# A change to a kernel

A Trainium2 kernel in Tile. Each change is traced through the code before it is run; then its result is given, and at the end why.

## The reference

~~~python
import jax, jax.numpy as jnp
from jax import lax
import numpy as np
D_MODEL = 2048
BATCH = 1
SEQ = 512
DEPTH = 1
CHUNK = 64
PLE_DIM = 256
EPS = 1e-6
ATT_HEAD_DIM = 64
ATT_WIDTH = D_MODEL // 2
ATT_HEADS = ATT_WIDTH // ATT_HEAD_DIM
BAND_CHUNKS = 9
MAX_REL_DIST = 256
GLA_HEADS = 4
GLA_WIDTH = D_MODEL // 2
GLA_DV = GLA_WIDTH // GLA_HEADS
GLA_KEY_WIDTH = GLA_WIDTH // 2
GLA_DK = GLA_KEY_WIDTH // GLA_HEADS
GLA_GATE_RANK = 16
GLA_GATE_TAU = 16.0
MIX_WIDTH = ATT_WIDTH + GLA_WIDTH
IN_SPLITS = (ATT_WIDTH, ATT_WIDTH, ATT_WIDTH,
             GLA_KEY_WIDTH, GLA_KEY_WIDTH,
             GLA_WIDTH, GLA_WIDTH,
             GLA_GATE_RANK)
IN_PROJ_WIDTH = sum(IN_SPLITS)
D_FF = 5632
CONV_WIDTH = 3
kernel_name = "hybrid_chunked_attn_gla_convffn_ple"
def rms_norm(x, w):
    xf = x.astype(jnp.float32)
    y = xf * lax.rsqrt(jnp.mean(xf * xf, axis=-1, keepdims=True) + EPS)
    return (y * w.astype(jnp.float32)).astype(x.dtype)
def split_cols(t, sizes):
    idx = [int(v) for v in np.cumsum(sizes)[:-1]]
    return jnp.split(t, idx, axis=-1)
def rel_pos_bias(table):
    q_idx = jnp.arange(CHUNK) + (BAND_CHUNKS - 1) * CHUNK
    k_idx = jnp.arange(BAND_CHUNKS * CHUNK)
    dist = jnp.clip(q_idx[:, None] - k_idx[None, :], -MAX_REL_DIST, MAX_REL_DIST) + MAX_REL_DIST
    return table[:, dist]
def chunked_band_attention(q, k, v, bias_table):
    B, T, H, hd = q.shape
    nc = T // CHUNK
    pad = (BAND_CHUNKS - 1) * CHUNK
    band = BAND_CHUNKS * CHUNK
    k_pad = jnp.pad(k, ((0, 0), (pad, 0), (0, 0), (0, 0)))
    v_pad = jnp.pad(v, ((0, 0), (pad, 0), (0, 0), (0, 0)))
    bias = rel_pos_bias(bias_table).astype(jnp.float32)[None]
    key_off = jnp.arange(band) - pad
    q_chunks = q.reshape(B, nc, CHUNK, H, hd).transpose(1, 0, 2, 3, 4)
    scale = hd ** -0.5
    neg = jnp.finfo(jnp.float32).min
    def one_chunk(args):
        c, qc = args
        start = c * CHUNK
        kb = lax.dynamic_slice_in_dim(k_pad, start, band, axis=1)
        vb = lax.dynamic_slice_in_dim(v_pad, start, band, axis=1)
        s = jnp.einsum('bqhd,bkhd->bhqk', qc, kb).astype(jnp.float32) * scale + bias
        valid = (start + key_off) >= 0
        s = jnp.where(valid[None, None, None, :], s, neg)
        pr = jax.nn.softmax(s, axis=-1).astype(vb.dtype)
        return jnp.einsum('bhqk,bkhd->bqhd', pr, vb)
    out = lax.map(one_chunk, (jnp.arange(nc), q_chunks))
    return out.transpose(1, 0, 2, 3, 4).reshape(B, T, H * hd)
def gated_linear_attention(q, k, v, log_a):
    B, T, H, dk = q.shape
    dv = v.shape[-1]
    nc = T // CHUNK
    def to_chunks(t):
        return t.reshape(B, nc, CHUNK, H, t.shape[-1]).transpose(0, 1, 3, 2, 4).astype(jnp.float32)
    qc = to_chunks(q) * (dk ** -0.5)
    kc = to_chunks(k)
    vc = to_chunks(v)
    b = jnp.cumsum(to_chunks(log_a), axis=3)
    b_last = b[:, :, :, -1:, :]
    q_dec = qc * jnp.exp(b)
    k_inv = kc * jnp.exp(-b)
    k_to_end = kc * jnp.exp(b_last - b)
    causal = jnp.tril(jnp.ones((CHUNK, CHUNK), dtype=bool))
    attn = jnp.where(causal, jnp.einsum('bnhid,bnhjd->bnhij', q_dec, k_inv), 0.0)
    o_intra = jnp.einsum('bnhij,bnhjv->bnhiv', attn, vc)
    chunk_update = jnp.einsum('bnhjd,bnhjv->bnhdv', k_to_end, vc)
    chunk_decay = jnp.exp(b_last[:, :, :, 0, :])
    def step(S, xs):
        upd, dec = xs
        return dec[..., None] * S + upd, S
    S0 = jnp.zeros((B, H, dk, dv), jnp.float32)
    _, S_prev = lax.scan(step, S0, (chunk_update.transpose(1, 0, 2, 3, 4),
                                    chunk_decay.transpose(1, 0, 2, 3)))
    S_prev = S_prev.transpose(1, 0, 2, 3, 4)
    o_inter = jnp.einsum('bnhid,bnhdv->bnhiv', q_dec, S_prev)
    o = o_intra + o_inter
    return o.transpose(0, 1, 3, 2, 4).reshape(B, T, H, dv)
def causal_depthwise_conv(u, w, bias):
    T = u.shape[1]
    up = jnp.pad(u, ((0, 0), (CONV_WIDTH - 1, 0), (0, 0)))
    y = bias
    for tap in range(CONV_WIDTH):
        y = y + up[:, tap:tap + T] * w[tap]
    return y
def setup_inputs(seed: int = 0) -> dict:
    key = jax.random.key(seed)
    ks = jax.random.split(key, 20)
    f32 = jnp.float32
    def nrm(k, shape, scale):
        return jax.random.normal(k, shape, f32) * scale
    def gain(k, shape):
        return 1.0 + 0.05 * jax.random.normal(k, shape, f32)
    return {
        "x": nrm(ks[0], (BATCH, SEQ, D_MODEL), 1.0),
        "p": nrm(ks[1], (DEPTH, BATCH, SEQ, PLE_DIM), 1.0),
        "norm_mix_w": gain(ks[2], (DEPTH, D_MODEL)),
        "w_in": nrm(ks[3], (DEPTH, D_MODEL, IN_PROJ_WIDTH), D_MODEL ** -0.5),
        "att_rel_bias": nrm(ks[4], (DEPTH, ATT_HEADS, 2 * MAX_REL_DIST + 1), 0.3),
        "w_gla_gate_up": nrm(ks[5], (DEPTH, GLA_GATE_RANK, GLA_KEY_WIDTH), GLA_GATE_RANK ** -0.5),
        "b_gla_gate": nrm(ks[6], (DEPTH, GLA_KEY_WIDTH), 0.5),
        "gla_norm_w": gain(ks[7], (DEPTH, GLA_DV)),
        "w_out": nrm(ks[8], (DEPTH, MIX_WIDTH, D_MODEL), MIX_WIDTH ** -0.5),
        "norm_ffn_w": gain(ks[9], (DEPTH, D_MODEL)),
        "w_ffn_up": nrm(ks[10], (DEPTH, D_MODEL, 2 * D_FF), D_MODEL ** -0.5),
        "w_ffn_conv": nrm(ks[11], (DEPTH, CONV_WIDTH, 2 * D_FF), CONV_WIDTH ** -0.5),
        "b_ffn_conv": nrm(ks[12], (DEPTH, 2 * D_FF), 0.02),
        "w_ffn_down": nrm(ks[13], (DEPTH, D_FF, D_MODEL), D_FF ** -0.5),
        "norm_ple_w": gain(ks[14], (DEPTH, D_MODEL)),
        "w_ple_gate": nrm(ks[15], (DEPTH, D_MODEL, D_MODEL), D_MODEL ** -0.5),
        "w_ple_proj": nrm(ks[16], (DEPTH, PLE_DIM, D_MODEL), PLE_DIM ** -0.5),
        "final_norm_w": gain(ks[17], (D_MODEL,)),
    }
def reference(x, p, norm_mix_w, w_in, att_rel_bias, w_gla_gate_up, b_gla_gate, gla_norm_w,
              w_out, norm_ffn_w, w_ffn_up, w_ffn_conv, b_ffn_conv, w_ffn_down,
              norm_ple_w, w_ple_gate, w_ple_proj, final_norm_w):
    B, T, _ = x.shape
    for i in range(DEPTH):
        h = rms_norm(x, norm_mix_w[i])
        proj = h @ w_in[i]
        q_a, k_a, v_a, q_g, k_g, v_g, r_g, gate_lr = split_cols(proj, IN_SPLITS)
        hs_a = (B, T, ATT_HEADS, ATT_HEAD_DIM)
        y_a = chunked_band_attention(q_a.reshape(hs_a), k_a.reshape(hs_a), v_a.reshape(hs_a),
                                     att_rel_bias[i])
        gate_logit = (gate_lr @ w_gla_gate_up[i] + b_gla_gate[i]).astype(jnp.float32)
        log_a = (jax.nn.log_sigmoid(gate_logit) / GLA_GATE_TAU).reshape(B, T, GLA_HEADS, GLA_DK)
        o_g = gated_linear_attention(q_g.reshape(B, T, GLA_HEADS, GLA_DK),
                                     k_g.reshape(B, T, GLA_HEADS, GLA_DK),
                                     v_g.reshape(B, T, GLA_HEADS, GLA_DV), log_a)
        o_g = rms_norm(o_g.astype(x.dtype), gla_norm_w[i]).reshape(B, T, GLA_WIDTH)
        y_g = o_g * jax.nn.silu(r_g)
        x = x + jnp.concatenate([y_a, y_g], axis=-1) @ w_out[i]
        h = rms_norm(x, norm_ffn_w[i])
        u = causal_depthwise_conv(h @ w_ffn_up[i], w_ffn_conv[i], b_ffn_conv[i])
        u_gate, u_val = jnp.split(u, 2, axis=-1)
        x = x + (jax.nn.gelu(u_gate) * u_val) @ w_ffn_down[i]
        h = rms_norm(x, norm_ple_w[i])
        g = jax.nn.sigmoid(h @ w_ple_gate[i])
        x = x + g * (p[i] @ w_ple_proj[i])
    return rms_norm(x, final_norm_w)
_drawn_inputs = setup_inputs
def setup_inputs(seed=0):
    import zlib
    import numpy as np
    out = dict(_drawn_inputs(seed))
    spreads = {}
    factors = {'gla_norm_w': 2.707, 'b_ffn_conv': 4.21, 'norm_ple_w': 21.289, 'att_rel_bias': 3.219}
    for name, (base, spread) in spreads.items():
        noise = np.random.default_rng([zlib.crc32(name.encode()), seed]).standard_normal(out[name].shape)
        drawn = base * np.exp(spread * noise) if base else spread * noise
        out[name] = __import__('jax').numpy.asarray(drawn.astype(out[name].dtype))
    for name, factor in factors.items():
        out[name] = (out[name] * factor).astype(out[name].dtype)
    return out
~~~

## The kernel

This version passes the check below. Parts that the changes do not touch are left out, as marked.

~~~python
from contextlib import ExitStack
import concourse.bass as bass
import concourse.tile as tile
from concourse import mybir
from concourse.masks import make_identity
from concourse._compat import with_exitstack
F32 = mybir.dt.float32
F32R = mybir.dt.float32r
I32 = mybir.dt.int32
AF = mybir.ActivationFunctionType
ALU = mybir.AluOpType
P = 128
T = 512
D = 2048
KD = D // P
CHUNK = 64
NCH = T // CHUNK
TT = T // P
EPS = 1e-6
DFF = 5632
FB = DFF // P
# ... lines 22 to 24 left out
OPS = ("R11", "R21", "R22", "N1", "T3", "N2", "T4")
PRODUCTS = {"P1": ("L11", "R11", "A"), "P2": ("L12", "R21", "B"), "P6": ("S2", "N2", "A"), "P5": ("S1", "N1", "C"),
            "P7": ("S3", "T3", "A"), "P3": ("S4", "R22", "C"), "P4": ("L22", "T4", "A")}
PLAIN = ("P1", "P2", "P6", "P5", "P7", "P3", "P4")
HALVES = ("P1", "P2", "P6", "P7", "P4", "P5", "P3")
# ... lines 30 to 34 left out
def encoder_block(ctx: ExitStack, tc: tile.TileContext, A, out):
    nc = tc.nc
    PSUM = bass.MemoryType.PSUM
    cp = ctx.enter_context(tc.tile_pool(name="const", bufs=1))
    tp = ctx.enter_context(tc.tile_pool(name="tmp", bufs=2))
    pg = ctx.enter_context(tc.tile_pool(name="pages", bufs=1))
    dp = ctx.enter_context(tc.tile_pool(name="dram", bufs=1, space=bass.MemoryType.DRAM))
    hctx = ExitStack()
    hp = hctx.enter_context(tc.tile_pool(name="h", bufs=1))
# ... lines 44 to 49 stand in the diff
    nc.gpsimd.memset(ones, 1.0)
    epst = cp.tile([P, 1], F32, name="epst")
    nc.gpsimd.memset(epst, EPS)
    warm = cp.tile([P, 1], F32, name="warm")
    nc.scalar.activation(warm, ones[:, 0:1], AF.Copy)
    pw = pa.tile([P, T], F32, tag="aux", name="pw")
    for _ in range(11):
        nc.tensor.matmul(pw[:, :P], ones, ones, start=True, stop=True)
    acc = cp.tile([P, T], F32, name="acc")
    rb = cp.tile([P, T], F32, name="rb")
    rtok = cp.tile([P, TT], F32, name="rtok")
    cw = cp.tile([P, 2 * FB, 4], F32, name="cw")
    counts = {}
    def page(ring, name, dt=F32, shape=(P, 1024)):
        tags = RINGS[ring]
        i = counts.get(ring, 0)
        counts[ring] = i + 1
        tag = tags[i % len(tags)]
        return page_pool(tag).tile(list(shape), dt, tag=tag, name=name)
# ... lines 69 to 76 left out
    def wtile(src, name, parts=1, between=None):
        n = src.shape[1]
        raw = page("wr", name + "_r")
        hi, lo = page("wh", name + "_h", F32R), page("wl", name + "_l", F32R)
# ... lines 81 to 93 left out
    def proj(po, srcs, acts, name, order=None):
        nk = len(acts)
        order = list(order or range(nk))
        per = 8
        tiles = {}
        for i, kt in enumerate(order):
            h = kt // per
            if h not in tiles:
                tiles[h] = srcs[h] if isinstance(srcs[h], tuple) else wtile(srcs[h], f"{name}_{h}")
            hi, lo = tiles[h]
            o = (kt % per) * P
            mm3(po, hi[:, o:o + P], lo[:, o:o + P], acts[kt], i == 0, i == nk - 1)
    def split(dst, src):
        nc.scalar.activation(dst[:, 0, :], src, AF.Copy)
        nc.vector.tensor_tensor(dst[:, 1, :], src, dst[:, 0, :].bitcast(F32), ALU.subtract)
    def split_scaled(dst, src, col):
        nc.scalar.activation(dst[:, 0, :], src, AF.Copy, scale=col)
# ... lines 111 to 121 stand in the diff
        for t in range(nt):
            for i, sumsq in enumerate(parts):
                nc.tensor.matmul(ms[:, t:t + 1], sumsq[:, t * P:(t + 1) * P], ones[:, 0:1],
                                 start=i == 0, stop=i == len(parts) - 1)
        w = tp.tile([P, 3 * TT], F32, tag="tok", name="tok")
        a, y, t = w[:, 0:nt], w[:, TT:TT + nt], w[:, 2 * TT:2 * TT + nt]
        nc.vector.tensor_scalar(a, ms[:, 0:nt], 1.0 / n, EPS, ALU.mult, ALU.add)
        nc.scalar.activation(y, a, AF.Sqrt)
        nc.vector.reciprocal(y, y)
        nc.vector.tensor_tensor(t, y, y, ALU.mult)
        nc.vector.scalar_tensor_tensor(t, t, -0.5, a, ALU.mult, ALU.mult)
        nc.vector.scalar_tensor_tensor(dst, t, 1.5, y, ALU.add, ALU.mult)
    def rstd_bc(rt):
        nt = rt.shape[1]
        dg = tp.tile([P, T], F32, tag="dg", name="dg", bufs=1)
        for t in range(nt):
            nc.vector.tensor_scalar(dg[:, t * P:(t + 1) * P], ident, rt[:, t:t + 1], None, ALU.mult)
        pb = psum_aux("pb")[:, :nt * P]
        nc.tensor.matmul(pb, ones, dg[:, :nt * P], start=True, stop=True)
        return pb
# ... lines 142 to 156 stand in the diff
    def xslot(i, name):
        return pairs[i % 8][:, i // 8, :]
    cols = cp.tile([P, 4 * KD + 6], F32, name="cols")
    nmix, nffn, nple, nfin = (cols[:, i * KD:(i + 1) * KD] for i in range(4))
    bgate = cols[:, 4 * KD:4 * KD + 4]
    gnw = cols[:, 4 * KD + 4:4 * KD + 6]
    h1 = []
    def load_input(kt):
        if kt == 0:
            nc.sync.dma_start(cols, A["cols"])
        xt = xslot(kt, f"x0_{kt}")
        nc.sync.dma_start(xt, A["x"][kt])
        h = slot(kt, f"h1_{kt}")
        split_scaled(h, xt, nmix[:, kt:kt + 1])
        h1.append(h)
        return xt
    def vproj(src, V, start=False):
        for c in range(2):
            ps = [psum_mm(f"v{c}_{t}") for t in range(TT)]
            for kp in range(KD // 2):
                first = start and c == 0
                xs = []
                if first and kp > 0:
                    xs.append(load_input(2 * kp))
                hi, lo = wtile(src[c, kp], f"wv{c}_{kp}", 2 if first and kp < 2 else 1,
# ... lines 182 to 206 left out
        r = tp.tile([P, T], F32, tag="sq", name="r")
# ... lines 208 to 210 left out
    with ExitStack() as mix:
# ... lines 212 to 341 left out
                        s3 = tp.tile([P, T], F32, tag="sq", name="s3")
# ... lines 343 to 360 left out
        with ExitStack() as actx:
# ... lines 362 to 410 left out
            def att_transpose(probs):
                PT = []
# ... lines 413 to 436 left out
            for b in range(9):
# ... lines 438 to 441 left out
                if b > 0:
                    PT = att_transpose(probs)
# ... lines 444 to 451 left out
    late.append(ctx.enter_context(tc.tile_pool(name="late", bufs=1, side="right", reuse_waits="tile")))
    xa = ctx.enter_context(tc.tile_pool(name="xa", bufs=1, side="right", reuse_waits="tile"))
    def scratch(name, shape):
        return dp.tile(list(shape), F32, name=name)
    def operand_scratch(name, kb):
        n = (min(4, kb), kb - 4)
# ... lines 458 to 478 stand in the diff
    for b in range(4):
        mix_pair(b)
    for j in range(4, 8):
# ... lines 482 to 498 stand in the diff
        for i in range(0, 4, 2):
            o = xtile(("R22", "T4")[i // 2], 0, "pp", F32)[:, 0, :].rearrange("p (s t) -> p s t", s=2)
            for s in range(2):
                m = 4 * m4 + i + s
                pp = psum_mm("pp")
                for k in range(2):
# ... lines 505 to 511 stand in the diff
    def aux_bank(name):
        nbank[0] += 1
# ... lines 514 to 629 stand in the diff
        for k in range(kb):
# ... lines 631 to 657 stand in the diff
    gd = [operand_scratch(f"g{i}", n // 2) for i, n in enumerate(CHUNKS)]
    x3d = scratch("x3d", (8, P, 2, T))
    def load_x(src, unit):
        unit.xs = page("c", "xs").rearrange("p (s t) -> p s t", s=2)
        nc.sync.dma_start(unit.xs, src[unit.u])
    def squares(t, first):
# ... lines 664 to 759 stand in the diff
        for k in range(n // 2):
            for second in range(2):
                f = f0 + k + second * n // 2
                order.append(f)
# ... lines 764 to 770 stand in the diff
    mids = streams[1:3] + [scratch("x2d_", (8, P, 2, T)), streams[3]]
# ... lines 772 to 799 stand in the diff
            m = 2 * i + j
# ... lines 801 to 867 stand in the diff
    import numpy as np
    k, m = w.shape
    return np.ascontiguousarray(w.reshape(k // 1024, 8, P, m // P, P).transpose(3, 0, 2, 1, 4).reshape(m // P, k // 1024, P, 1024))
def _vblocks(w):
    import numpy as np
    return np.ascontiguousarray(w.reshape(KD // 2, 2, P, 2, T).transpose(3, 0, 2, 1, 4).reshape(2, KD // 2, P, 1024))
def _layout(x, p, norm_mix_w, w_in, att_rel_bias, w_gla_gate_up, b_gla_gate, gla_norm_w,
            w_out, norm_ffn_w, w_ffn_up, w_ffn_conv, b_ffn_conv, w_ffn_down,
            norm_ple_w, w_ple_gate, w_ple_proj, final_norm_w):
# ... lines 877 to 897 left out
    for ci, n in enumerate(CHUNKS):
# ... lines 899 to 910 left out
    A = {}
    for n, a in arrays.items():
        A[n] = nc.dram_tensor("in_" + n, a.shape, mybir.dt.from_np(a.dtype), kind="ExternalInput").ap()
# ... lines 914 to 919 left out
~~~

## The check

Each version is built for the chip and then run in the instruction-level simulator with its race detector on. The run must end, and the outputs must be finite and agree with the reference within bounds. A version can fail by a data race, a semaphore race, a deadlock, NaN or inf, wrong values, a read of memory that it has not written, or a refusal by the build. The simulator fills memory that was never written with NaN and refuses most reads of bytes that still belong to an earlier tile. Tile gives a tile its slot at its first write; tiles of one tag take their slots in the order in which the code first writes them, while other ready work may be reordered; a deadlock over slots is found when the kernel is built. The race detector takes semaphore waits and drains, with what follows from them, as order. Queue order serves between TensorE's matmuls and transposes, except in the row-tile case below; on another engine it does not order a compute instruction's write after an earlier compute instruction's read, whatever the distance. It also counts as data races, when nothing orders them, two engines on one PSUM bank and 32-partition quadrant, reads included; two matmuls from different row tiles of one tiling mode into one bank and quadrant; and two Pool instructions in which different Q7 cores both read or both write the same 16 partitions, the cores being counted from each operand's start partition. A wait on an engine's compute instruction covers its earlier compute instructions. Most reads of SBUF or PSUM bytes last written under another tensor's name are refused, padding included.

## Change 1, to the kernel above

~~~diff
--- before.py
+++ after.py
@@ -44,6 +44,18 @@
     pctx = ExitStack()
     pm = pctx.enter_context(tc.tile_pool(name="pm", bufs=4, space=PSUM))
     pa = pctx.enter_context(tc.tile_pool(name="pa", bufs=4, space=PSUM))
+    class InOrder:
+        def __init__(self, engine):
+            self.engine, self.on = engine, False
+        def __getattr__(self, name):
+            f = getattr(self.engine, name)
+            def call(*args, **kw):
+                ins = f(*args, **kw)
+                if self.on:
+                    tc.keep_in_program_order(ins)
+                return ins
+            return call
+    vec, act, ten = InOrder(nc.vector), InOrder(nc.scalar), InOrder(nc.tensor)
     ident = cp.tile([P, P], F32, name="ident")
     make_identity(nc, ident)
     ones = cp.tile([P, P], F32, name="ones")
@@ -111,11 +123,11 @@
         nc.vector.scalar_tensor_tensor(dst[:, 1, :], src, col, dst[:, 0, :].bitcast(F32), ALU.mult, ALU.subtract)
     def sq_acc(src, first, cl=slice(0, T)):
         if first:
-            nc.scalar.activation(acc[:, cl], src, AF.Square)
+            act.activation(acc[:, cl], src, AF.Square)
         else:
             s = tp.tile([P, T], F32, tag="sq", name="sq")[:, cl]
-            nc.scalar.activation(s, src, AF.Square)
-            nc.vector.tensor_tensor(acc[:, cl], acc[:, cl], s, ALU.add)
+            act.activation(s, src, AF.Square)
+            vec.tensor_tensor(acc[:, cl], acc[:, cl], s, ALU.add)
     def rstd_tok(parts, n, dst):
         nt = parts[0].shape[1] // P
         ms = psum_aux("ms")
@@ -142,15 +154,15 @@
     def rstd_wide(sumsq, n, dst):
         c = sumsq.shape[1]
         ms = psum_aux("msw")[:, :c]
-        nc.tensor.matmul(ms, ones, sumsq, start=True, stop=True)
-        nc.scalar.activation(dst, ms, AF.Ln, scale=1.0 / n, bias=epst)
+        ten.matmul(ms, ones, sumsq, start=True, stop=True)
+        act.activation(dst, ms, AF.Ln, scale=1.0 / n, bias=epst)
         a = tp.tile([P, T], F32, tag="nwa", name="nwa", bufs=1)[:, :c]
         t = tp.tile([P, T], F32, tag="dg", name="nwt", bufs=1)[:, :c]
-        nc.vector.tensor_scalar(a, ms, 1.0 / n, EPS, ALU.mult, ALU.add)
-        nc.scalar.activation(dst, dst, AF.Exp, scale=-0.5)
-        nc.vector.tensor_tensor(t, dst, dst, ALU.mult)
-        nc.vector.scalar_tensor_tensor(t, t, -0.5, a, ALU.mult, ALU.mult)
-        nc.vector.scalar_tensor_tensor(dst, t, 1.5, dst, ALU.add, ALU.mult)
+        vec.tensor_scalar(a, ms, 1.0 / n, EPS, ALU.mult, ALU.add)
+        act.activation(dst, dst, AF.Exp, scale=-0.5)
+        vec.tensor_tensor(t, dst, dst, ALU.mult)
+        vec.scalar_tensor_tensor(t, t, -0.5, a, ALU.mult, ALU.mult)
+        vec.scalar_tensor_tensor(dst, t, 1.5, dst, ALU.add, ALU.mult)
     def slot(i, name, dt=F32R):
         return hp.tile([P, 2, T], dt, tag=f"h{i}", name=name)
     pairs = [pg.tile([P, 2, T], F32, tag=t, name=f"pair_{t}") for t in PAIR_TAGS]
@@ -458,21 +470,31 @@
         return {(op, g): dp.tile([P, n[g] * 256], F32, name=f"{name}_{op}{g}") for op in OPS for g in range(2)}
     def store_operand(xd, op, k, src):
         c = k % 4 * 256
-        nc.gpsimd.dma_start(xd[op, k // 4][:, c:c + 256], src)
+        nc.sync.dma_start(xd[op, k // 4][:, c:c + 256], src)
     def store_pair(xd, k, a, b, parts=None):
         t = page("x", "tp").rearrange("p (o t) -> p o t", o=4)
         a0, a1, b0, b1 = a[:, 0:256], a[:, 256:512], b[:, 0:256], b[:, 256:512]
         store_operand(xd, "R11", k, a0)
         store_operand(xd, "R21", k, b0)
         store_operand(xd, "R22", k, b1)
-        nc.vector.tensor_tensor(t[:, 0, :], a0, a1, ALU.subtract)
+        vec.tensor_tensor(t[:, 0, :], a0, a1, ALU.subtract)
         store_operand(xd, "N1", k, t[:, 0, :])
-        nc.vector.tensor_tensor(t[:, 1, :], b1, a1, ALU.subtract)
+        vec.tensor_tensor(t[:, 1, :], b1, a1, ALU.subtract)
         store_operand(xd, "T3", k, t[:, 1, :])
-        nc.vector.scalar_tensor_tensor(t[:, 2, :], t[:, 0, :], -1.0, b1, ALU.mult, ALU.subtract)
+        vec.scalar_tensor_tensor(t[:, 2, :], t[:, 0, :], -1.0, b1, ALU.mult, ALU.subtract)
         store_operand(xd, "N2", k, t[:, 2, :])
-        nc.vector.scalar_tensor_tensor(t[:, 3, :], t[:, 2, :], -1.0, b0, ALU.mult, ALU.subtract)
+        vec.scalar_tensor_tensor(t[:, 3, :], t[:, 2, :], -1.0, b0, ALU.mult, ALU.subtract)
         store_operand(xd, "T4", k, t[:, 3, :])
+    X_TAGS = [(op, g) for op in ("R11", "R21", "N2", "N1", "T3", "R22", "T4") for g in range(2)]
+    xb = []
+    def xtile(op, g, name, dt=F32R):
+        pool = xa if X_TAGS.index((op, g)) < 6 else xb[0]
+        return pool.tile([P, 2, 1024], dt, tag=f"{op}{g}", name=name)
+    pt = page("x", "pT").rearrange("p (k t) -> p k t", k=2)
+    nc.sync.dma_start(pt, A["p"].rearrange("k p t -> p k t"))
+    ps_ = xtile("N2", 1, "ps").rearrange("p h (k t) -> p k h t", k=2)
+    for k in range(2):
+        split(ps_[:, k], pt[:, k, :])
     mixd = operand_scratch("mix", 8)
     def mix_pair(b):
         store_pair(mixd, b, pairs[b][:, 0, :], pairs[b][:, 1, :])
@@ -482,17 +504,10 @@
         gate_block(j)
         mix_pair(j)
     hctx.close()
-    xb = ctx.enter_context(tc.tile_pool(name="xb", bufs=1, reuse_waits="tile"))
-    X_TAGS = [(op, g) for op in ("R11", "R21", "N2", "N1", "T3", "R22", "T4") for g in range(2)]
-    def xtile(op, g, name, dt=F32R):
-        pool = xa if X_TAGS.index((op, g)) < 6 else xb
-        return pool.tile([P, 2, 1024], dt, tag=f"{op}{g}", name=name)
+    xb.append(ctx.enter_context(tc.tile_pool(name="xb", bufs=1, reuse_waits="tile")))
+    pad = xb[0].tile([P, 8], F32, tag="pad", name="pad")
+    nc.gpsimd.memset(pad, 0.0)
     nc.sync.dma_start(cw, A["conv"])
-    pt = xtile("R22", 1, "pT", F32)[:, 0, :].rearrange("p (k t) -> p k t", k=2)
-    nc.sync.dma_start(pt, A["p"].rearrange("k p t -> p k t"))
-    ps_ = xtile("T4", 1, "ps").rearrange("p h (k t) -> p k h t", k=2)
-    for k in range(2):
-        split(ps_[:, k], pt[:, k, :])
     ppd = scratch("ppd", (8, 2, P, T))
     for m4 in range(4):
         hi, lo = wtile(A["w_ple_proj"][m4], f"wpp{m4}")
@@ -505,7 +520,7 @@
                     c0 = ((i + s) * 2 + k) * P
                     mm3(pp, hi[:, c0:c0 + P], lo[:, c0:c0 + P], ps_[:, k], k == 0, k == 1)
                 nc.scalar.activation(o[:, s, :], pp, AF.Copy)
-                nc.gpsimd.dma_start(ppd[m % 8, m // 8], o[:, s, :])
+                nc.sync.dma_start(ppd[m % 8, m // 8], o[:, s, :])
     pctx.close()
     pp_ = ctx.enter_context(tc.tile_pool(name="banks", bufs=1, space=PSUM, reuse_waits="tile"))
     nbank = [0]
@@ -514,116 +529,134 @@
         return pp_.tile([P, T], F32, tag=f"b{6 + nbank[0] % 2}", name=name)
     aux[0] = aux_bank
     class Stage:
-        def __init__(self, name, units, kb, xd, weights, after, last=PLAIN, begin=None, chained=False,
-                     dma_sums=False):
+        def __init__(self, name, units, kb, xd, weights, after, sums, edge, last=PLAIN, begin=None, chained=False):
             self.name, self.kb, self.xd, self.weights, self.after = name, kb, xd, weights, after
-            self.begin = begin or (lambda u: None)
-            self.chained, self.dma_sums, self.tail, self.quarter = chained, dma_sums, None, None
+            self.begin = begin
+            self.chained, self.tail, self.quarter = chained, None, None
             self.n = (4, kb - 4 - chained)
             self.x = {}
-            self.units = [Unit(self, u, last if i == len(units) - 1 else PLAIN)
+            n = len(units)
+            self.units = [Unit(self, u, last if i == n - 1 else PLAIN, edge if i in (0, n - 1) else sums)
                           for i, u in enumerate(units)]
             self.units[-1].last = True
             self.units[0].first = True
-        def prepare(self, op, g):
+        def load(self, op, g):
             w = self.n[g] * 256
             t = xtile(op, g, f"{self.name}_{op}{g}")
             self.x[op, g] = t
+            nc.sync.dma_start(t[:, 1, :w].bitcast(F32), self.xd[op, g][:, :w])
+        def split(self, op, g):
+            w = self.n[g] * 256
+            t = self.x[op, g]
             raw = t[:, 1, :w]
-            nc.sync.dma_start(raw.bitcast(F32), self.xd[op, g][:, :w])
-            nc.scalar.activation(t[:, 0, :w], raw.bitcast(F32), AF.Copy)
-            nc.vector.tensor_tensor(raw, raw.bitcast(F32), t[:, 0, :w].bitcast(F32), ALU.subtract)
-        def prepare_last(self, op):
-            t, c, src = self.x[op, 1], slice(768, 1024), self.tail[op]
-            nc.scalar.activation(t[:, 0, c], src, AF.Copy)
-            nc.vector.tensor_tensor(t[:, 1, c], src, t[:, 0, c].bitcast(F32), ALU.subtract)
+            act.activation(t[:, 0, :w], raw.bitcast(F32), AF.Copy)
+            vec.tensor_tensor(raw, raw.bitcast(F32), t[:, 0, :w].bitcast(F32), ALU.subtract)
+            if self.chained and g == 1:
+                c, src = slice(768, 1024), self.tail[op]
+                act.activation(t[:, 0, c], src, AF.Copy)
+                vec.tensor_tensor(t[:, 1, c], src, t[:, 0, c].bitcast(F32), ALU.subtract)
+    LOADS = {"dma": ("L11", "L12", "S1", "S3", "L22"), "dve": ("L11", "L12", "L21", "L22"),
+             "s3": ("L11", "L12", "L21", "L22")}
     class Unit:
-        def __init__(self, stage, u, order):
-            self.stage, self.u, self.order = stage, u, order
+        def __init__(self, stage, u, order, sums):
+            self.stage, self.u, self.order, self.sums = stage, u, order, sums
             self.first = self.last = False
-            self.w = {}
-            if stage.dma_sums:
-                self.raw = ("L11", "L12", "S1", "S2", "S3", "S4", "L22")
-                self.uses = dict(L11=2, L12=2, S1=2, S2=2, S3=1, S4=1, L22=1)
+            self.w, self.tag = {}, {}
+            if sums == "dma":
+                self.uses = dict(L11=2, L12=2, S1=2, S2=2, S3=1, L22=1)
+                self.made = {"S2", "S4"}
+                self.owed = 1
             else:
-                self.raw = ("L11", "L12", "S2", "S1", "L21", "S4", "L22")
-                self.uses = dict(L11=3, L12=2, S1=2, S2=2, L21=2, S4=1, L22=2)
-            self.summed = False
+                self.uses = dict(L11=3, L12=2, S1=2, S2=2, L21=2, L22=2)
+                self.made = {"S1", "S2", "S3", "S4"}
+                self.owed = 2
             self.parts = dict(C11=2, C12=2, C22=2, C21=1)
+            self.have = set()
+            self.o = None
             self.banks = {}
-    def base(unit):
-        return 7 * unit.index
+    free = [f"r{i}" for i in range(8)]
+    wanted = []
     def raw_page(unit, name):
-        s = base(unit) + unit.raw.index(name)
-        t = pg.tile([P, 1024], F32, tag=f"r{s % 8}", name=name.lower())
+        unit.tag[name] = free.pop(0)
+        t = pg.tile([P, 1024], F32, tag=unit.tag[name], name=name.lower())
         unit.w[name] = t
         return t
-    def load(s):
-        i, j = divmod(s, 7)
-        if i >= len(units):
-            return
-        unit, name = units[i], units[i].raw[j]
-        n = unit.stage.kb * P
-        src = lambda q: unit.stage.weights(unit.u, q)
-        if name[0] == "L":
-            nc.sync.dma_start(raw_page(unit, name)[:, :n], src(name))
-        elif unit.stage.dma_sums and name in ("S1", "S3"):
+    def issue():
+        while wanted:
+            unit, name = wanted[0]
+            if len(free) <= sum(u.owed for u in units[max(0, unit.index - 2):unit.index]):
+                return
+            wanted.pop(0)
+            n = unit.stage.kb * P
             t = raw_page(unit, name)[:, :n]
-            nc.sync.dma_start(t, src("L21"))
-            nc.gpsimd.dma_start(t, src("L22" if name == "S1" else "L11"), accum_op=ALU.add)
+            src = lambda q: unit.stage.weights(unit.u, q)
+            if name[0] == "L":
+                nc.sync.dma_start(t, src(name))
+            else:
+                nc.sync.dma_start(t, src("L21"))
+                nc.gpsimd.dma_start(t, src("L22" if name == "S1" else "L11"), accum_op=ALU.add)
     def used(unit, name):
         unit.uses[name] -= 1
         if unit.uses[name] == 0:
-            load(base(unit) + unit.raw.index(name) + 8)
-    def add(unit, name, p, q):
+            free.append(unit.tag[name])
+            issue()
+    def make(unit, name):
+        if name not in unit.made:
+            return
+        unit.made.discard(name)
         n = unit.stage.kb * P
-        t = unit.w[name] if name in unit.w else raw_page(unit, name)
-        nc.vector.tensor_tensor(t[:, :n], unit.w[p][:, :n], unit.w[q][:, :n], ALU.add)
-    def ensure(unit, name):
-        if name == "L21":
-            if not unit.summed:
-                unit.summed = True
-                ensure(unit, "S1")
-                add(unit, "L21", "L21", "L11")
+        w = lambda q: unit.w[q][:, :n]
+        if name == "S1":
+            unit.owed -= 1
+            vec.tensor_tensor(raw_page(unit, "S1")[:, :n], w("L21"), w("L22"), ALU.add)
+            used(unit, "L21")
+            used(unit, "L22")
+            if unit.sums == "s3":
+                unit.made.discard("S3")
+                nc.gpsimd.dma_start(w("L21"), w("L11"), accum_op=ALU.add)
                 used(unit, "L11")
-            return
-        if name[0] == "L" or name in unit.w:
-            return
-        p, q = {"S1": ("L21", "L22"), "S2": ("S1", "L11"), "S4": ("S2", "L12")}[name]
-        if p != "L21":
-            ensure(unit, p)
-        add(unit, name, p, q)
-        used(unit, p)
-        used(unit, q)
-    def operand(unit, prod):
-        name = PRODUCTS[prod][0]
-        return "L21" if name == "S3" and not unit.stage.dma_sums else name
+        elif name == "S2":
+            make(unit, "S1")
+            unit.owed -= 1
+            vec.tensor_tensor(raw_page(unit, "S2")[:, :n], w("S1"), w("L11"), ALU.add)
+            used(unit, "S1")
+            used(unit, "L11")
+        elif name == "S3":
+            make(unit, "S1")
+            if "S3" in unit.made or unit.sums == "dve":
+                vec.tensor_tensor(w("L21"), w("L21"), w("L11"), ALU.add)
+                used(unit, "L11")
+        else:
+            vec.tensor_tensor(w("S2"), w("S2"), w("L12"), ALU.add)
+            used(unit, "L12")
     def prep(i):
         if i >= len(steps):
             return
         unit, prod = steps[i]
-        name = operand(unit, prod)
+        name = PRODUCTS[prod][0]
         n = unit.stage.kb * P
-        ensure(unit, name)
-        raw = unit.w[name]
+        make(unit, name)
+        if prod == unit.order[0]:
+            make(unit, "S1")
+        if i + 1 < len(steps):
+            nxt, p = steps[i + 1]
+            if nxt is unit and not (PRODUCTS[p][0] == "S4" and "P6" not in unit.w and prod != "P6"):
+                if not (prod == "P6" and PRODUCTS[p][0] == "S4"):
+                    make(unit, PRODUCTS[p][0])
+        key = {"S4": "S2"}.get(name, "L21" if name == "S3" and unit.sums != "dma" else name)
+        raw = unit.w[key]
         hi, lo = page("wh", "wh", F32R), page("wl", "wl", F32R)
-        nc.scalar.activation(hi[:, :n], raw[:, :n], AF.Copy)
-        nc.vector.tensor_tensor(lo[:, :n], raw[:, :n], hi[:, :n].bitcast(F32), ALU.subtract)
+        act.activation(hi[:, :n], raw[:, :n], AF.Copy)
+        vec.tensor_tensor(lo[:, :n], raw[:, :n], hi[:, :n].bitcast(F32), ALU.subtract)
         unit.w[prod] = hi, lo
-        used(unit, name)
-        if i + 1 < len(steps):
-            nxt, np_ = steps[i + 1]
-            ensure(nxt, operand(nxt, np_))
-    def bank(unit, name):
-        if name not in unit.banks:
-            tag = "ABC".index(name) + 3 * (unit.index % 2)
-            unit.banks[name] = pp_.tile([P, T], F32, tag=f"b{tag}", name="acc" + name)
-            return unit.banks[name], True
-        return unit.banks[name], False
+        used(unit, key)
     def product(unit, prod):
         _, op, b = PRODUCTS[prod]
-        t, fresh = bank(unit, b)
-        t = t[:, 0:256]
+        fresh = b not in unit.banks
+        if fresh:
+            tag = "ABC".index(b) + 3 * (unit.index % 2)
+            unit.banks[b] = pp_.tile([P, T], F32, tag=f"b{tag}", name="acc" + b)
+        t = unit.banks[b][:, 0:256]
         hi, lo = unit.w[prod]
         st = unit.stage
         kb = st.kb
@@ -631,27 +664,26 @@
             x = st.x[op, k // 4]
             c = slice(k % 4 * 256, k % 4 * 256 + 256)
             w = slice(k * P, k * P + P)
-            end = k == kb - 1
             kw = {} if fresh else {"skip_group_check": True}
-            nc.tensor.matmul(t, hi[:, w], x[:, 0, c], start=fresh and k == 0, stop=False, **kw)
-            nc.tensor.matmul(t, hi[:, w], x[:, 1, c], start=False, stop=False, **kw)
-            nc.tensor.matmul(t, lo[:, w], x[:, 0, c], start=False, stop=end, **kw)
-        if not hasattr(unit, "o"):
+            ten.matmul(t, hi[:, w], x[:, 0, c], start=fresh and k == 0, stop=False, **kw)
+            ten.matmul(t, hi[:, w], x[:, 1, c], start=False, stop=False, **kw)
+            ten.matmul(t, lo[:, w], x[:, 0, c], start=False, stop=k == kb - 1, **kw)
+    def collect(unit, prod):
+        t = unit.banks[PRODUCTS[prod][2]][:, 0:256]
+        if unit.o is None:
             unit.o = page("u", "u").rearrange("p (s t) -> p s t", s=2)
-            unit.have = set()
-        q = {"P1": [("C11", 1)], "P2": [("C11", 1)], "P6": [("C12", 1)], "P5": [("C22", -1)],
-             "P7": [("C22", -1)], "P3": [("C12", 1)], "P4": [("C21", -1)]}[prod]
-        for quarter, sign in q:
-            s, h = int(quarter[1]) - 1, int(quarter[2]) - 1
-            dst = unit.o[:, s, 256 * h:256 * h + 256]
-            if quarter not in unit.have:
-                unit.have.add(quarter)
-                nc.scalar.activation(dst, t, AF.Copy, scale=float(sign))
-            else:
-                nc.vector.tensor_tensor(dst, dst, t, ALU.add if sign > 0 else ALU.subtract)
-            unit.parts[quarter] -= 1
-            if unit.last and st.quarter and unit.parts[quarter] == 0:
-                st.quarter(unit, quarter)
+        quarter, sign = {"P1": ("C11", 1), "P2": ("C11", 1), "P6": ("C12", 1), "P5": ("C22", -1),
+                         "P7": ("C22", -1), "P3": ("C12", 1), "P4": ("C21", -1)}[prod]
+        s, h = int(quarter[1]) - 1, int(quarter[2]) - 1
+        dst = unit.o[:, s, 256 * h:256 * h + 256]
+        if quarter not in unit.have:
+            unit.have.add(quarter)
+            act.activation(dst, t, AF.Copy, scale=float(sign))
+        else:
+            vec.tensor_tensor(dst, dst, t, ALU.add if sign > 0 else ALU.subtract)
+        unit.parts[quarter] -= 1
+        if unit.last and unit.stage.quarter and unit.parts[quarter] == 0:
+            unit.stage.quarter(unit, quarter)
     x_in = A["x"].rearrange("(s m) p t -> m p s t", s=2)
     streams = [x_in] + [scratch(f"x{i}d", (8, P, 2, T)) for i in range(1, 4)]
     h2d, h3d = operand_scratch("h2", 8), operand_scratch("h3", 8)
@@ -664,96 +696,83 @@
         for s in range(2):
             sq_acc(t[:, s, :], first and s == 0)
     def residual(dst, unit):
-        nc.vector.tensor_tensor(unit.xs, unit.o, unit.xs, ALU.add)
-        nc.gpsimd.dma_start(dst[unit.u], unit.xs)
+        vec.tensor_tensor(unit.xs, unit.o, unit.xs, ALU.add)
+        nc.sync.dma_start(dst[unit.u], unit.xs)
     def normed(xd, col, unit):
         m = unit.u
         for s in range(2):
-            nc.scalar.activation(unit.o[:, s, :], unit.xs[:, s, :], AF.Copy, scale=col[:, m + 8 * s:m + 8 * s + 1])
+            act.activation(unit.o[:, s, :], unit.xs[:, s, :], AF.Copy, scale=col[:, m + 8 * s:m + 8 * s + 1])
         store_pair(xd, m, unit.o[:, 0, :], unit.o[:, 1, :])
     def last_quarter(nxt, col):
         def quarter(unit, name):
             m, s, h = unit.u, int(name[1]) - 1, int(name[2]) - 1
             c = slice(256 * h, 256 * h + 256)
-            nc.vector.tensor_tensor(unit.xs[:, s, c], unit.o[:, s, c], unit.xs[:, s, c], ALU.add)
-            nc.scalar.activation(unit.o[:, s, c], unit.xs[:, s, c], AF.Copy, scale=col[:, m + 8 * s:m + 8 * s + 1])
+            vec.tensor_tensor(unit.xs[:, s, c], unit.o[:, s, c], unit.xs[:, s, c], ALU.add)
+            act.activation(unit.o[:, s, c], unit.xs[:, s, c], AF.Copy, scale=col[:, m + 8 * s:m + 8 * s + 1])
             a0, a1, b0, b1 = (unit.o[:, i // 2, 256 * (i % 2):256 * (i % 2) + 256] for i in range(4))
             if name == "C11":
                 t = page("x", "tp").rearrange("p (o t) -> p o t", o=4)
                 nxt().tail = dict(R11=a0, R21=b0, R22=b1, N1=t[:, 0, :], T3=t[:, 1, :], N2=t[:, 2, :], T4=t[:, 3, :])
             t = nxt().tail
             if name == "C12":
-                nc.vector.tensor_tensor(t["N1"], a0, a1, ALU.subtract)
-                nc.vector.scalar_tensor_tensor(t["N2"], t["N1"], -1.0, b1, ALU.mult, ALU.subtract)
-                nc.vector.tensor_tensor(t["T3"], b1, a1, ALU.subtract)
+                vec.tensor_tensor(t["N1"], a0, a1, ALU.subtract)
+                vec.scalar_tensor_tensor(t["N2"], t["N1"], -1.0, b1, ALU.mult, ALU.subtract)
+                vec.tensor_tensor(t["T3"], b1, a1, ALU.subtract)
             if name == "C21":
-                nc.vector.scalar_tensor_tensor(t["T4"], t["N2"], -1.0, b0, ALU.mult, ALU.subtract)
+                vec.scalar_tensor_tensor(t["T4"], t["N2"], -1.0, b0, ALU.mult, ALU.subtract)
         return quarter
-    def after_norm(src_dst, xd, col):
+    def after_norm(dst, xd, col):
         def after(unit):
             first = unit.first
+            sq = lambda h: sq_acc(unit.xs[:, h, :], first and h == 0)
             if unit.last:
-                return [lambda: nc.gpsimd.dma_start(src_dst[unit.u], unit.xs), lambda: squares(unit.xs, first)], True
-            return [None, lambda: residual(src_dst, unit), lambda: squares(unit.xs, first),
-                    lambda: normed(xd, col, unit)], False
+                return [(0, lambda: nc.sync.dma_start(dst[unit.u], unit.xs)), (2, lambda: sq(0)), (4, lambda: sq(1))]
+            return [(0, lambda: residual(dst, unit)), (1, lambda: normed(xd, col, unit)), (3, lambda: sq(0)),
+                    (4, lambda: sq(1))]
         return after
     def after_add(dst):
-        def after(unit):
-            return [None, lambda: residual(dst, unit)], False
-        return after
+        return lambda unit: [(2 if unit.first else 0, lambda: residual(dst, unit))]
     rb2 = rb[:, None, :].broadcast_to([P, 2, T])
     held = {}
     def after_up(unit):
-        f, c = unit.u, None
-        tasks = []
+        f = unit.u
         def scale():
-            if unit.first:
-                rstd_wide(acc, D, rb)
-            nc.vector.tensor_tensor(unit.o, unit.o, rb2, ALU.mult)
+            vec.tensor_tensor(unit.o, unit.o, rb2, ALU.mult)
             unit.c = page("c", "cv").rearrange("p (s t) -> p s t", s=2)
         def tap(s, j):
             blk = s * FB + f
             u, c = unit.o[:, s, :], unit.c[:, s, :]
             if j == 2:
-                nc.scalar.activation(c, u, AF.Identity, scale=cw[:, blk, 2:3], bias=cw[:, blk, 3:4])
+                act.activation(c, u, AF.Identity, scale=cw[:, blk, 2:3], bias=cw[:, blk, 3:4])
             else:
                 d = 2 - j
-                nc.vector.scalar_tensor_tensor(c[:, d:], u[:, :T - d], cw[:, blk, j:j + 1], c[:, d:], ALU.mult, ALU.add)
+                vec.scalar_tensor_tensor(c[:, d:], u[:, :T - d], cw[:, blk, j:j + 1], c[:, d:], ALU.mult, ALU.add)
         def gate():
-            nc.scalar.activation(unit.c[:, 0, :], unit.c[:, 0, :], AF.Gelu_apprx_tanh)
             g = unit.c[:, 1, :]
-            nc.vector.tensor_tensor(g, unit.c[:, 0, :], g, ALU.mult)
+            vec.tensor_tensor(g, unit.c[:, 0, :], g, ALU.mult)
             ci, k, second = unit.slot
             if not second:
                 held[0] = g
             else:
                 store_pair(gd[ci], k, held[0], g)
-        tasks.append(scale)
-        for s in range(2):
-            tasks.append(lambda s=s: [tap(s, 2), tap(s, 1), tap(s, 0)])
-        tasks.append(gate)
-        return tasks, False
-    def begin_gate(unit):
+        return [(0, scale), (0, lambda: tap(0, 2)), (0, lambda: tap(1, 2)), (1, lambda: [tap(0, 1), tap(0, 0)]),
+                (2, lambda: act.activation(unit.c[:, 0, :], unit.c[:, 0, :], AF.Gelu_apprx_tanh)),
+                (2, lambda: [tap(1, 1), tap(1, 0)]), (3, gate)]
+    def load_gate(unit):
         load_x(streams[3], unit)
         unit.pp = page("x", "ppl").rearrange("p (s t) -> p s t", s=2)
         nc.sync.dma_start(unit.pp, ppd[unit.u].rearrange("s p t -> p s t"))
-    def gated(unit, c=slice(0, T)):
-        o, w = unit.o[:, :, c], c.stop - c.start
-        if unit.first:
-            rstd_wide(acc, D, rb)
-        nc.vector.tensor_tensor(o, o, rb[:, None, c].broadcast_to([P, 2, w]), ALU.mult)
-        nc.scalar.activation(o, o, AF.Sigmoid)
-        nc.vector.tensor_tensor(o, o, unit.pp[:, :, c], ALU.mult)
-        nc.vector.tensor_tensor(unit.xs[:, :, c], unit.xs[:, :, c], o, ALU.add)
-        for s in range(2):
-            sq_acc(unit.xs[:, s, c], unit.first and s == 0, c)
+    def gate_steps(unit, c=slice(0, T)):
+        o, w, xs = unit.o[:, :, c], c.stop - c.start, unit.xs[:, :, c]
+        sq = lambda h: sq_acc(xs[:, h, :], unit.first and h == 0, c)
+        return [(0, lambda: vec.tensor_tensor(o, o, rb[:, None, c].broadcast_to([P, 2, w]), ALU.mult)),
+                (0, lambda: act.activation(o, o, AF.Sigmoid)),
+                (1, lambda: vec.tensor_tensor(o, o, unit.pp[:, :, c], ALU.mult)),
+                (2, lambda: vec.tensor_tensor(xs, xs, o, ALU.add)), (3, lambda: sq(0)), (4, lambda: sq(1))]
     def after_gate(unit):
-        def finished():
-            gated(unit)
-            nc.gpsimd.dma_start(x3d[unit.u], unit.xs)
-        return [None, finished], False
+        return gate_steps(unit) + [(3, lambda: nc.sync.dma_start(x3d[unit.u], unit.xs))]
     blk2 = lambda w: lambda m, q: w[m + 8 * (q[1] == "2"), int(q[2]) - 1]
-    stages = [Stage("wo", list(range(8)), 8, mixd, blk2(A["w_out"]), after_norm(streams[1], h2d, nffn),
+    stages = [Stage("wo", list(range(8)), 8, mixd, blk2(A["w_out"]), after_norm(streams[1], h2d, nffn), "s3", "dma",
                     begin=lambda u: load_x(streams[0], u))]
     order, f0, slots = [], 0, {}
     for ci, n in enumerate(CHUNKS):
@@ -764,7 +783,7 @@
                 slots[f] = (ci, k, second)
         f0 += n
     stages.append(Stage("up", order, 8, h2d, lambda f, q: A["w_up"][f + FB * (q[1] == "2"), int(q[2]) - 1], after_up,
-                        chained=True, dma_sums=True))
+                        "dma", "dma", chained=True))
     stages[0].quarter = last_quarter(lambda: stages[1], nffn)
     for u in stages[1].units:
         u.slot = slots[u.u]
@@ -772,28 +791,31 @@
     for ci, n in enumerate(CHUNKS):
         stages.append(Stage(f"dn{ci}", list(range(8)), n // 2, gd[ci], blk2(A[f"w_dn{ci}"]),
                             after_add(mids[ci + 1]) if ci < 2 else after_norm(streams[3], h3d, nple),
-                            begin=lambda u, s=mids[ci]: load_x(s, u)))
-    stages.append(Stage("pg", list(range(8)), 8, h3d, blk2(A["w_ple_gate"]), after_gate, last=HALVES,
-                        begin=begin_gate, chained=True))
+                            "dve", "dma", begin=lambda u, s=mids[ci]: load_x(s, u)))
+    stages.append(Stage("pg", list(range(8)), 8, h3d, blk2(A["w_ple_gate"]), after_gate, "s3", "s3", last=HALVES,
+                        begin=load_gate, chained=True))
     stages[4].quarter = last_quarter(lambda: stages[5], nple)
     units = [u for st in stages for u in st.units]
     steps = []
     for i, u in enumerate(units):
         u.index = i
         steps += [(u, p) for p in u.order]
-    for s in range(8):
-        load(s)
-    for op in [PRODUCTS[p][1] for p in stages[0].units[0].order]:
-        for g in range(2):
-            stages[0].prepare(op, g)
-    prep(0)
-    prep(1)
-    pending = []
+    for u in units:
+        wanted += [(u, name) for name in LOADS[u.sums]]
+    issue()
+    agenda = [[] for _ in range(len(steps) + 14)]
+    for a, b in zip(stages, stages[1:]):
+        i0 = 7 * a.units[-1].index
+        for n, p in enumerate(b.units[0].order):
+            op = PRODUCTS[p][1]
+            done = [PRODUCTS[q][1] for q in a.units[-1].order].index(op)
+            for g in range(2):
+                start = max(done + 1, 3) if g and b.chained else done + 1
+                agenda[i0 + start].append((0, lambda b=b, op=op, g=g: b.load(op, g)))
+                agenda[i0 + (6 + n if g else max(done + 4, n + 3))].append((1, lambda b=b, op=op, g=g: b.split(op, g)))
     x3 = {}
-    def rms_tokens(parts):
-        rt = tp.tile([P, TT], F32, tag="rt", name="rt")[:, :2]
-        rstd_tok(parts, D, rt)
-        return rstd_bc(rt)
+    out2 = out.rearrange("(s m) p t -> m p s t", s=2)
+    lo_half, hi_half = slice(0, 256), slice(256, T)
     def reload(i):
         t = xtile(("R11", "R21")[i // 2], i % 2, "x3", F32)
         for j in range(2):
@@ -801,67 +823,65 @@
             if m < 7:
                 x3[m] = t[:, j, :].rearrange("p (s t) -> p s t", s=2)
                 nc.sync.dma_start(x3[m], x3d[m])
-    out2 = out.rearrange("(s m) p t -> m p s t", s=2)
-    def finish(c, pb):
-        for m in range(8):
-            t = x3[m]
-            for s in range(2):
-                b = m + 8 * s
-                nc.vector.scalar_tensor_tensor(t[:, s, c], t[:, s, c], nfin[:, b:b + 1], pb, ALU.mult, ALU.mult)
-            nc.sync.dma_start(out2[m][:, :, c], t[:, :, c])
+    def weigh(m):
+        for s in range(2):
+            act.activation(x3[m][:, s, :], x3[m][:, s, :], AF.Copy, scale=nfin[:, m + 8 * s:m + 8 * s + 1])
+    end = len(steps) - 7
+    for n in range(2):
+        agenda[end + 1].append((0, lambda n=n: reload(n)))
+        agenda[end + 2].append((0, lambda n=n: reload(2 + n)))
+    for m in range(7):
+        agenda[end + (4, 4, 4, 4, 5, 5, 5)[m]].append((2, lambda m=m: weigh(m)))
+    for op in [PRODUCTS[p][1] for p in PLAIN]:
+        for g in range(2):
+            stages[0].load(op, g)
+            stages[0].split(op, g)
+    prep(0)
+    prep(1)
+    for e in (vec, act, ten):
+        e.on = True
     for i, (unit, prod) in enumerate(steps):
         j = i % 7
         st = unit.stage
-        if j == 0 and not unit.first:
+        if j == (6 if st.name == "dn0" and unit.first else 0) and st.begin:
             st.begin(unit)
+        todo = sorted(agenda[i], key=lambda x: x[0])
+        for k, f in todo:
+            if k == 0:
+                f()
         prep(i + 2)
-        final = unit is units[-1]
-        si = stages.index(st)
-        if (unit.last or unit.first) and si + unit.last < len(stages):
-            nxt = stages[si + 1] if unit.last else st
-            if (unit.last and si + 1 < len(stages)) or (unit.first and si > 0):
-                at = j if unit.last else 7 + j
-                done = {PRODUCTS[p][1]: n for n, p in enumerate(stages[stages.index(nxt) - 1].units[-1].order)}
-                for n, p in enumerate(nxt.units[0].order):
-                    op = PRODUCTS[p][1]
-                    for g in range(2):
-                        when = max(done[op] + 1, n + 1 + 3 * g)
-                        if when == at and (op, g) not in nxt.x:
-                            nxt.prepare(op, g)
-        if unit.first and st.chained:
-            st.prepare_last(PRODUCTS[unit.order[min(j + 1, 6)]][1]) if 0 < j < 6 else None
-            if j == 0:
-                for p in unit.order[:2]:
-                    st.prepare_last(PRODUCTS[p][1])
         product(unit, prod)
-        if pending:
-            left = 7 - j
-            for _ in range(-(-len(pending) // left)):
-                task = pending.pop(0)
-                if task:
-                    task()
-        if j == 6 and unit.first:
-            st.begin(unit)
-        if final and prod in ("P1", "P2"):
-            for n in range(2):
-                reload(2 * (prod == "P2") + n)
-        if final and prod == "P4":
-            lo_half = slice(0, 256)
-            gated(unit, lo_half)
-            x3[unit.u] = unit.xs
-            pb0 = rms_tokens([acc[:, lo_half]])
-        if j == 6 and not final:
-            tasks, now = st.after(unit)
-            assert not pending
-            if now:
-                for t in tasks:
-                    if t:
-                        t()
-            else:
-                pending = list(tasks)
-    hi_half = slice(256, T)
-    gated(unit, hi_half)
+        for k, f in todo:
+            if k:
+                f()
+        if j == 6 and unit.first and st.chained:
+            rstd_wide(acc, D, rb)
+        if unit is units[-1] and j == 6:
+            for e in (vec, act, ten):
+                e.on = False
+        collect(unit, prod)
+        if unit is units[-1]:
+            if prod == "P4":
+                for _, f in gate_steps(unit, lo_half):
+                    f()
+        elif j == 6:
+            for at, f in st.after(unit):
+                agenda[i + 1 + at].append((2, f))
+    def rms_tokens(parts):
+        rt = tp.tile([P, TT], F32, tag="rt", name="rt")[:, :2]
+        rstd_tok(parts, D, rt)
+        return rstd_bc(rt)
+    def finish(c, pb):
+        for m in range(8):
+            t = x3[m][:, :, c]
+            nc.vector.tensor_tensor(t, t, pb[:, None, :].broadcast_to([P, 2, 256]), ALU.mult)
+            (nc.sync if m % 2 else nc.scalar).dma_start(out2[m][:, :, c], t)
+    pb0 = rms_tokens([acc[:, lo_half]])
+    for _, f in gate_steps(unit, hi_half):
+        f()
     pb1 = rms_tokens([acc[:, hi_half]])
+    x3[7] = unit.xs
+    weigh(7)
     finish(lo_half, pb0)
     finish(hi_half, pb1)
 def _blocks(w):
~~~

### Trace

1. Hunks, in order.
- `InOrder` wrappers `vec`, `act`, `ten` around the three engines; `sq_acc` and `rstd_wide` move to them.
- `store_operand` and the `ppd` store move from `nc.gpsimd` to `nc.sync`. `pT` becomes a page of ring "x". `ps_` moves from T4/1 to N2/1. Pool `xb` is opened through a list, with a small `pad` tile.
- `Stage` gets `load` and `split`. `Unit` gets three ways to form sums, with a free list over tags r0..r7. `product` loses its evacuation to `collect`.
- Post-unit work becomes `(offset, f)` pairs placed in `agenda`.
- The tail changes: `reload`, `weigh`, `gate_steps` and `finish`, over `x3d`, `x3`, `acc` and `unit.xs`.

2. `ps_`: `X_TAGS.index(("N2", 1))` is 5, so `xtile` takes `xa`, which is already open; `xb[0]` is not needed yet. Its shape `[P, 2, 1024]`, viewed as `p k h t`, holds both k halves, and `split(ps_[:, k], pt[:, k, :])` writes both planes before `mm3` reads them. The next N2/1 tile comes from `stages[0].load`, after that loop in the code. The R22/T4 tiles for `o` are requested after `xb.append`. `pad` is written and never read. This closes.

3. Can the raw free list run empty or deadlock? For a "dve" unit, four loads take r slots. `prep` of P1 makes S1 (one page), `prep` of P2 makes S2 (one page). The total is 6 of 8, so two loads of the following unit can be ahead.
- `prep` of P5 makes S3 in L21 and frees L11 (uses 3: P1, S2, S3), then frees S1.
- `prep` of P7 makes S4 in S2, freeing L12, then frees L21. P3 frees S2 and P4 frees L22.
- Before the next unit's P1 all six are back. That unit holds four, and a later unit may load only while `len(free)` exceeds the owed 2, so two pages remain for S1 and S2.

For "dma" there are five loads plus S2, again six, with one owed. For "s3" the sum L21+L11 is a DMA after S1 is read, and L11 is still held for S2. Every page is reused after its last use in code order. This closes.

4. Is `S4` written over `S2` before P6 has read it? With PLAIN, `prep(P6)` sees P5 next; `prep(P7)` sees P3 next and makes S4 after P6's hi/lo exist. With HALVES the next after P5 is P3, also after P6. This closes.

5. Stage crossing, wo to up, with i0 the first step of unit 7. Unit 6's `normed` runs at offset 1, that is i0+1, and stores k=6 of `h2d`. Group 1 loads wait for `max(done + 1, 3)`, so i0+3 at the earliest: store first. Group 0 needs k 0..3, stored earlier. The chained fourth block comes from `self.tail`: R11 is split at i0+6, after C11 is complete at P2 (j=1). N2 is split at i0+8, after P3 (j=5). T4 is split at i0+12, after P4's collect (j=6). First use of op n is at i0+7+n, later than its split at i0+6+n. This closes.

6. `rstd_wide(acc, D, rb)` runs at j=6 of the first chained unit. The last squares of the stage before are at offsets 2 and 4 of that same unit, so `acc` is complete. `scale` for that unit is at the next unit's j=0. This closes.

7. The residual streams: dn1's unit 0 loads `mids[1][0]`, stored by dn0's unit 0 about seven units before. dn0's unit 0 loads `streams[1][0]`, stored in stage wo. This closes.

8. Tail: which code writes `x3d[m]`, and does it come before `reload`? The store is in `after_gate`: `[(3, lambda: nc.sync.dma_start(x3d[unit.u], unit.xs))]`, placed by `agenda[i + 1 + at].append((2, f))`. With `end = len(steps) - 7`, the last unit (u=7) occupies steps end..end+6. Unit 6 finishes at i = end-1, so its store lands in `agenda[end + 3]`. Unit 5 finishes at end-8, and its store lands in `agenda[end - 4]`.

9. The reads: `agenda[end + 1]` holds `reload(0)` and `reload(1)`, m = 0..3. `agenda[end + 2]` holds `reload(2)` and `reload(3)`. With `m = 2 * i + j`, `reload(3)` has m = 6 and 7. The guard `if m < 7` skips 7 but lets 6 through: `nc.sync.dma_start(x3[m], x3d[m])` for m=6 is emitted at step end+2.

10. So the load of `x3d[6]` at end+2 precedes its only store at end+3. Could the entry order rescue it? `todo` is sorted within one step only, and these are different steps. Could Tile order the load after the store? Tile derives dependencies from accesses already traced, so the earlier-traced read becomes a write-after-read: the store waits for the load. Could an earlier write exist? `x3d = scratch("x3d", (8, P, 2, T))` is written only in `after_gate`, at most once per unit, and block 6 belongs to unit 6 alone.

11. Check against the version before: `after_gate` returned `[None, finished]`. At j=0 the `None` was popped, at j=1 `finished` ran with the store, and the reloads 2 and 3 followed in that same trip under `prod == "P2"`. There the store came first. The change moved the store two steps later and the reload only one, which reverses them.

12. Consequence: the load of 128 × 2 × 512 words brings never-written DRAM into the second half of tile R21/1. `weigh(6)`, placed at end+5, reads it, and `finish` would store it to `out2[6]`. No later copy repairs it.

13. Remaining tail. `weigh(7)` follows both halves' squares and `x3[7] = unit.xs`. `gate_steps(unit, lo_half)` after P4 (j=4 in HALVES) finds C11 and C21 complete. `finish` reads one PSUM operand, `pb`, and one SBUF operand, which is legal on VectorE. These close.

14. Weighing: the read of `x3d[6]` before its store is fixed by the traced order, on every schedule. No build refusal or slot cycle was found in the printed lines, though ring definitions are left out. The forecast is a read of never-written memory, which the simulator has filled with NaN; a report as NaN is the near alternative.

Verdict before the run: it reads memory that it has not written, or goes out of bounds (chance of passing: 4 in 100).

### Result

The version produced NaN or inf.

~~~text
NonfiniteError: x3d_5328 has 131072 nan elements, 100%
~~~

## Trying a fix

Steps 8 to 10 already found this fault. The message's 131072 elements are 128 × 2 × 512, one whole block of `x3d`, hence 100%: block 6, loaded by `reload(3)` at `end + 2`, while its only store stands in `agenda[end + 3]`. The load must follow that store.

~~~diff
--- before.py
+++ after.py
@@ -830,5 +830,5 @@
     for n in range(2):
         agenda[end + 1].append((0, lambda n=n: reload(n)))
-        agenda[end + 2].append((0, lambda n=n: reload(2 + n)))
+        agenda[end + 2 + 2 * n].append((0, lambda n=n: reload(2 + n)))
     for m in range(7):
         agenda[end + (4, 4, 4, 4, 5, 5, 5)[m]].append((2, lambda m=m: weigh(m)))
~~~

`reload(2)` stays at `end + 2`, where blocks 4 and 5 are stored. `reload(3)` moves to `end + 4`, after the store at `end + 3`, and still precedes `weigh(6)` at `end + 5`. Tile R21/1 was last read by P2 at `end + 1`. The in-order ScalarE may wait at `weigh(6)`, but the store needs only the addition at `end + 2`, so no cycle appears. The remaining risk is a second fault, such as a race in the tail, that the NaN hid. Chance of passing: 83 in 100.

The patched version passed the check.

The pass bears out both the order of the load after the store and the absence of a hidden second fault in the check; the patched version was not run on a chip. The patch cures the fault. It gives up only lead: `reload(3)` now starts one step before `weigh(6)` instead of three. The printed stores and reloads of the other blocks need no mending.

## Why change 1 failed

The deciding rule is write before read: Tile takes dependencies in trace order, so a store traced after a load can only be made to wait for it. That is how Tile tracks dependencies; the printed code gives the order of the two accesses, and the check's NaN fill made the early read visible. In the older kernel `finished` ran before the reloads in the P2 trip, which protected the block. By the code a chip would be harmed: `out2[6]` would be built from whatever that HBM block held (not run).

The trace in hindsight. The trace found the cause, and the patched version passed once the load stood after the store. The failure showed as the NaN that step 14 called "the near alternative".

Step 12 is false in "the second half of tile R21/1": in `reload(3)` block 6 has j = 0, so it is the first half, `t[:, 0, :]`. Step 3 is false in "after S1 is read": in `make`, the DMA that adds L11 into L21 is issued right after the addition that makes S1 from L21 and L22, before any read of S1. What it must follow is that addition's read of L21, and the code does place it after.

Step 10's reading that Tile cannot order the load after a store traced later is borne out. Step 14 leaned on unseen ring definitions for its slot claim; the failing version was built and ran as far as the NaN, so no build refusal came first.

To carry over. When a change moves a DRAM store into a step schedule, compute, for every block, the traced place of its store and of each load of it; Tile's dependencies follow trace order, so a load traced first reads the old bytes.
